# A change to a kernel

A Trainium2 kernel in raw Bass. Each change is traced through the code before it is run; then its result is given, and at the end why.

## The inputs

From the reference program:

~~~python
D_MODEL = 1024
BATCH = 1
SEQ = 4096
DEPTH = 1
CHUNK = 64
D_MIX = D_MODEL
SB_HEADS = 8
SB_HEAD_DIM = 64
SB_WIDTH = SB_HEADS * SB_HEAD_DIM
LRU_WIDTH = D_MIX - SB_WIDTH
LRU_BLOCKS = 8
LRU_BLOCK_W = LRU_WIDTH // LRU_BLOCKS
CONV_W = 4
RG_C = 8.0
Q_BLOCK = 128
N_GROUPS = 4
EXPERTS_PER_GROUP = 8
N_EXPERTS = N_GROUPS * EXPERTS_PER_GROUP
TOP_K_FINE = 2
D_EXPERT = 512
EPS = 1e-6
IN_COLS = 3 * SB_WIDTH + 2 * LRU_WIDTH
kernel_name = "hymba_stickbreak_rglru_hiermoe"
_drawn_inputs = setup_inputs
def setup_inputs(seed: int = 0) -> dict:
    key = jax.random.key(seed)
    ks = jax.random.split(key, 24)
    f32 = jnp.float32
    nrm = lambda k, shp, fan: jax.random.normal(k, shp, f32) * (fan ** -0.5)
    u_dec = jax.random.uniform(ks[10], (LRU_WIDTH,), f32, 0.9, 0.999)
    a0 = u_dec ** (1.0 / RG_C)
    lam = jnp.log(a0) - jnp.log1p(-a0)
    return {
        "x": jax.random.normal(ks[0], (BATCH, SEQ, D_MODEL), f32),
        "norm1_g": 1.0 + 0.05 * jax.random.normal(ks[1], (D_MODEL,), f32),
        "w_in": nrm(ks[2], (D_MODEL, IN_COLS), D_MODEL),
        "conv_w": nrm(ks[3], (CONV_W, LRU_WIDTH), CONV_W),
        "conv_b": 0.02 * jax.random.normal(ks[4], (LRU_WIDTH,), f32),
        "w_rgate": nrm(ks[5], (LRU_BLOCKS, LRU_BLOCK_W, LRU_BLOCK_W), LRU_BLOCK_W),
        "b_rgate": 0.02 * jax.random.normal(ks[6], (LRU_WIDTH,), f32),
        "w_igate": nrm(ks[7], (LRU_BLOCKS, LRU_BLOCK_W, LRU_BLOCK_W), LRU_BLOCK_W),
        "b_igate": 0.02 * jax.random.normal(ks[8], (LRU_WIDTH,), f32),
        "lam": lam,
        "sb_norm_g": 1.0 + 0.05 * jax.random.normal(ks[9], (SB_WIDTH,), f32),
        "lru_norm_g": 1.0 + 0.05 * jax.random.normal(ks[11], (LRU_WIDTH,), f32),
        "w_out": nrm(ks[12], (D_MIX, D_MODEL), D_MIX),
        "norm2_g": 1.0 + 0.05 * jax.random.normal(ks[13], (D_MODEL,), f32),
        "w_group": nrm(ks[14], (D_MODEL, N_GROUPS), D_MODEL),
        "b_group": 0.01 * jax.random.normal(ks[15], (N_GROUPS,), f32),
        "w_fine": nrm(ks[16], (D_MODEL, N_EXPERTS), D_MODEL),
        "b_fine": 0.01 * jax.random.normal(ks[17], (N_EXPERTS,), f32),
        "w_e_gate": nrm(ks[18], (N_EXPERTS, D_MODEL, D_EXPERT), D_MODEL),
        "w_e_up": nrm(ks[19], (N_EXPERTS, D_MODEL, D_EXPERT), D_MODEL),
        "w_e_down": nrm(ks[20], (N_EXPERTS, D_EXPERT, D_MODEL), D_EXPERT),
        "final_g": 1.0 + 0.05 * jax.random.normal(ks[21], (D_MODEL,), f32),
    }
def setup_inputs(seed=0):
    import zlib
    import numpy as np
    out = dict(_drawn_inputs(seed))
    spreads = {}
    factors = {'b_rgate': 6.326, 'b_igate': 5.089, 'b_group': 58.7, 'b_fine': 5.428}
    for name, (base, spread) in spreads.items():
        noise = np.random.default_rng([zlib.crc32(name.encode()), seed]).standard_normal(out[name].shape)
        drawn = base * np.exp(spread * noise) if base else spread * noise
        out[name] = __import__('jax').numpy.asarray(drawn.astype(out[name].dtype))
    for name, factor in factors.items():
        out[name] = (out[name] * factor).astype(out[name].dtype)
    return out
~~~

## The kernel

This version passes the check below. Parts that the changes do not touch are left out, as marked.

~~~python
from contextlib import ExitStack
import numpy as np
import concourse.bass as bass
from concourse import mybir
F32 = mybir.dt.float32
F32R = mybir.dt.float32r
BF16 = mybir.dt.bfloat16
I32 = mybir.dt.int32
U32 = mybir.dt.uint32
ALU = mybir.AluOpType
ACT = mybir.ActivationFunctionType
AX = mybir.AxisListType
P = 128
D = 1024
S = 4096
DC = D // P
GT = 512
NG = S // GT
TT = GT // P
NT = S // P
HD = 64
W_SB = 512
W_LRU = 512
NP = W_SB // P
MIX_TOP = 229344
NL = W_LRU // P
# ... lines 27 to 32 left out
DE = 512
FC = DE // P
# ... lines 35 to 37 left out
MATRICES = 3
WM = D * DE // P
LEAD = 2
PIECES = 4
# ... lines 42 to 46 left out
    def sem(name):
        held.append(nc.alloc_semaphore(name))
        return held[-1]
# ... lines 50 to 57 left out
def hold(engine, k, semaphore, value):
    engine.wait_ge(semaphore, value)
    engine.sem_inc(k.passed, 1)
def f32(ap):
    return ap.bitcast(F32)
class Constants:
    def __init__(self, nc, k, io, sem):
        self.nc, self.k, self.io = nc, k, io
        self.filled, self.selected, self.loaded = sem("c_filled"), sem("c_selected"), sem("c_loaded")
# ... lines 67 to 83 left out
    def load_others(self, sp):
        k, io = self.k, self.io
        with self.nc.allow_non_contiguous_dma(reason="parameters of a few KB, once"):
            col = lambda v: v.rearrange("(c p) -> p c", p=P)
            for dst, src in ((k.g_mix[:, 0:NP], io.sb_norm_g), (k.g_mix[:, NP:2 * NP], io.lru_norm_g),
                             (k.conv_b, io.conv_b), (k.b_r, io.b_rgate), (k.b_i, io.b_igate), (k.lam, io.lam)):
                sp.dma_start(dst[:], col(src)).then_inc(self.loaded, 16)
            sp.dma_start(k.conv_w[:], io.conv_w.rearrange("t (c p) -> p t c", p=P)).then_inc(self.loaded, 16)
        for dst, src in ((k.b_router[:, 0:NGRP], io.b_group), (k.b_router[:, NGRP:], io.b_fine)):
            sp.dma_start(dst, src.unsqueeze(0).partition_broadcast(P)).then_inc(self.loaded, 16)
class NormedGroups:
    def __init__(self, nc, k, io, sb, ps, sem, tag):
        self.nc, self.k, self.io = nc, k, io
# ... lines 97 to 104 left out
        self.x_loaded = [sem(f"{tag}x_loaded{t}") for t in range(TT)]
# ... lines 106 to 112 left out
    def load(self, sp, G):
        for t in range(TT):
            sp.dma_start(self.x[:, t, :], self.io.x[bass.ds(G * GT + t * P, P), :]).then_inc(self.x_loaded[t], 16)
# ... lines 116 to 118 left out
    def norm(self, act, G):
        nc = self.nc
        for t in range(TT):
            act.wait_ge(self.x_loaded[t], G * 16 + 16)
            if t > 0:
                act.wait_ge(self.squared, G * TT + t)
            nc.scalar.activation(self.junk[:], self.x[:, t, :], ACT.Square,
                                 accum_out=self.sumsq[:, t:t + 1]).then_inc(self.squared, 1)
        act.wait_ge(self.squared, G * TT + TT)
# ... lines 128 to 164 left out
    def await_first(self, pe, G):
        pe.wait_ge(self.x_scaled, G * TT + TT)
# ... lines 167 to 176 left out
class RawWeights:
    def __init__(self, nc, src, cols, raw, sem, tag, depth=2):
        self.nc, self.src, self.raw, self.depth = nc, src, raw, depth
        self.arrived = [sem(f"{tag}w_arrived{i}") for i in range(depth)]
    def load(self, sp, c):
        i = c % self.depth
        sp.dma_start(self.raw[:, i, :], self.src[c * P:(c + 1) * P, :]).then_inc(self.arrived[i], 16)
class SplitWeights:
    def __init__(self, nc, src, cols, sb, sem, tag, gain=None, ahead=None):
# ... lines 186 to 188 left out
        self.source = ahead or RawWeights(nc, src, cols, sb(tag + "w_raw", [P, 2, cols]), sem, tag)
# ... lines 190 to 192 left out
    def load(self, sp, chunks=range(DC)):
        for c in chunks:
            if c >= self.depth:
                sp.wait_ge(self.low_ready, c - self.depth + 1)
            self.source.load(sp, c)
    def factor(self, c):
        return 1.0 if self.gain is None else self.gain[:, c:c + 1]
    def high(self, act, chunks=range(DC)):
        for c in chunks:
# ... lines 202 to 204 left out
    def low(self, dve, chunks=range(DC)):
        for c in chunks:
# ... lines 207 to 219 left out
class StoredGroups:
    def __init__(self, nc, io, hi, lo, early, banks, sem):
        self.nc, self.io, self.hi, self.lo, self.early, self.banks = nc, io, hi, lo, early, banks
# ... lines 223 to 225 left out
    def load(self, sp, G, first, last, dst_hi, dst_lo, loaded):
        for dst, src in ((dst_hi, self.io.u_hi), (dst_lo, self.io.u_lo)):
            rows = src[first * P:last * P, G * GT:(G + 1) * GT].rearrange("(c p) s -> p c s", p=P)
            sp.dma_start(f32(dst), rows).then_inc(loaded, 16)
    def load_early(self, sp, G):
        self.load(sp, G, 0, 5, self.early[:, :, 0, :], self.early[:, :, 1, :], self.early_loaded)
    def load_sixth(self, sp, G):
        self.load(sp, G, 5, 6, self.sixth[:, 0:1, :], self.sixth[:, 1:2, :], self.sixth_loaded)
    def load_odd(self, sp, G):
        self.load(sp, G, 0, 6, self.hi[:, 0:6, :], self.lo[:, 0:6, :], self.odd_loaded)
    def load_tail(self, sp, G):
        self.load(sp, G, 6, DC, self.hi[:, 6:DC, :], self.lo[:, 6:DC, :], self.tail_loaded)
# ... lines 238 to 250 left out
    def product(self, pe, odd, bank, weights, col, chunks, first=0, last=DC - 1):
        for c in chunks:
            hi, lo = self.chunk(odd, c)
            for n, (w, u) in enumerate(((weights.hi, hi), (weights.hi, lo), (weights.lo, hi))):
# ... lines 255 to 265 left out
def qkv(nc, k, io, ug, const, next_weights, groups):
    with ExitStack() as outer:
        sb, ps, sem = alloc(nc, outer)
        weights = SplitWeights(nc, io.w_in[:, 0:3 * W_SB], 3 * W_SB, sb, sem, "qkv_", gain=k.g_norm1)
        with ExitStack() as ctx:
            sb, ps, sem = alloc(nc, ctx)
            out = [ps(f"qkv_out{i}", [P, GT]) for i in range(4)]
            dv_tr = ps("qkv_dv_tr", [P, 2, 2, TT, HD])
            st_hi = [sb(f"qkv_st_hi{i}", [P, GT], F32R) for i in range(4)]
            st_lo = [sb(f"qkv_st_lo{i}", [P, GT], F32R) for i in range(4)]
            v = sb("qkv_v", [P, NP, GT + 1])
            dv = sb("qkv_dv", [P, NP, GT])
# ... lines 278 to 281 left out
            v_zeroed = sem("qkv_v_zeroed")
            dv_ready = sem("qkv_dv_ready")
# ... lines 284 to 294 stand in the diff
                pe.wait_ge(dv_staged, G * NP + j + 2)
            def pe_dv(pe, G, j):
                for jj in (j, j + 1):
                    for b in range(TT):
                        for half in range(2):
                            lanes = slice(half * HD, (half + 1) * HD)
# ... lines 301 to 303 left out
            def pe_group(pe, G, last, lead=LEAD):
                pe.wait_ge(qk_low, G * 8 + lead)
                ug.leading_products(pe, G, out[:lead], weights, [2 * W_SB + j * P for j in range(lead)], v_done)
                for j in range(lead, NP):
                    pe.wait_ge(qk_low, G * 8 + j + 1)
                    ug.product(pe, G, out[j], weights, 2 * W_SB + j * P, range(DC)).then_inc(v_done, 1)
                for j in range(NP):
                    pe.wait_ge(v_copied, G * NP + j + 1)
# ... lines 312 to 317 left out
                for j in range(NP):
                    pe.wait_ge(qk_low, G * 8 + j + 5)
                    if j < NP - 1:
# ... lines 321 to 335 left out
            def _(pe):
                hold(pe, k, const.selected, 1)
                hold(pe, k, ug.x_scaled, TT)
                hold(pe, k, ug.lo_ready, 2)
                ug.transpose(pe, 0, 0)
                pe_group(pe, 0, False, NP)
# ... lines 342 to 344 left out
            def split_high(act, G, m):
                act.wait_ge(qk_done, G * 8 + m + 1)
                act.wait_ge(qk_stored[m % 4], G * 64 + (m // 4) * 32 + 32)
                nc.scalar.activation(st_hi[m % 4][:], out[m % 4][:], ACT.Copy).then_inc(qk_high, 1)
            def stage_dv(act, G, j):
                act.wait_ge(dv_transposed, G * NP + j + NP + 1)
                act.wait_ge(dv_stored[j % 2], G * 32 + (j // 2) * 16 + 16)
# ... lines 352 to 354 left out
            def act_group(act, G, first, last):
                if not first:
                    ug.high(act, G, range(2, DC))
                for j in range(NP):
                    act.wait_ge(v_done, G * NP + j + 1)
                    act.wait_ge(v_carried, G * NP + j + 1)
# ... lines 361 to 386 left out
            def dve_group(dve, G, first, last):
                if not first:
                    ug.low(dve, G, range(2, DC))
                for j in range(NP):
                    dve.wait_ge(v_copied, G * NP + j + 1)
                    dve.wait_ge(dv_transposed, G * NP + j + 1)
                    nc.vector.tensor_tensor(dv[:, j, :], v[:, j, 0:GT], v[:, j, 1:GT + 1],
                                            ALU.subtract).then_inc(dv_ready, 1)
                    nc.vector.tensor_copy(k.v_last[:, bass.ds(G * TT + j * NT, TT)], v[:, j, P::P])
                    dve.wait_ge(dv_ready, G * NP + j + 1)
# ... lines 397 to 405 left out
            def _(dve):
                nc.vector.memset(v[:], 0.0).then_inc(v_zeroed, 1)
                dve.wait_ge(v_zeroed, 1)
                dve.sem_inc(v_carried, NP)
                dve.sem_inc(ug.lo_ready, 2)
                dve.sem_inc(qk_low, 4)
                dve.sem_inc(dv_transposed, NP)
# ... lines 413 to 422 left out
            def store_qk(sp, G, m):
                dst_hi, dst_lo = (io.q_hi, io.q_lo) if m < 4 else (io.k_hi, io.k_lo)
                hold(sp, k, qk_low, G * 8 + m + 5)
                rows = slice((m % 4) * P, (m % 4 + 1) * P)
                sp.dma_start(dst_hi[rows, bass.ds(G * GT, GT)], f32(st_hi[m % 4][:])).then_inc(qk_stored[m % 4], 16)
                sp.dma_start(dst_lo[rows, bass.ds(G * GT, GT)], f32(st_lo[m % 4][:])).then_inc(qk_stored[m % 4], 16)
            def store_dv(sp, G, j):
                hold(sp, k, dv_staged, G * NP + j + 3)
                dst = io.dv[bass.ds(G * GT, GT), j * P:(j + 1) * P].rearrange("(b p) c -> p b c", p=P)
                sp.dma_start(dst, st_dv[j % 2][:].rearrange("p (b c) -> p b c", b=TT)).then_inc(dv_stored[j % 2], 16)
# ... lines 433 to 435 left out
            def store_rows(sp, G):
                hold(sp, k, ug.lo_ready, G * DC + DC + 2)
                for dst, src in ((io.u_hi, ug.hi), (io.u_lo, ug.lo)):
                    rows = dst[:, bass.ds(G * GT, GT)].rearrange("(c p) s -> p c s", p=P)
                    sp.dma_start(rows, f32(src[:])).then_inc(u_stored, 16)
            def sp_group(sp, G, last):
# ... lines 442 to 447 left out
                for m in range(8):
                    store_qk(sp, G, m)
                    if 0 < m <= NP:
                        store_dv(sp, G, m - 1)
            @block.sync
            def _(sp):
                for s in qk_stored:
                    sp.sem_inc(s, 32)
                for s in dv_stored:
                    sp.sem_inc(s, 16)
                ug.load(sp, 0)
                const.load_gain(sp)
                weights.load(sp)
                const.load_others(sp)
                for c in range(2):
                    next_weights.load(sp, c)
                with sp.Fori(0, NG - 1) as G:
                    sp_group(sp, G, False)
# ... lines 466 to 475 stand in the diff
        weights = SplitWeights(nc, io.w_in[:, 3 * W_SB:], 2 * W_LRU, sb, sem, "lru_", gain=k.g_norm1, ahead=ahead)
# ... lines 477 to 480 left out
        with ExitStack() as ctx:
# ... lines 482 to 514 left out
            m_ready = sem("lru_m_ready")
            in_ready = sem("lru_in_ready")
# ... lines 517 to 523 stand in the diff
                return slice(half * HD, (half + 1) * HD)
            def sp_stores(sp, G):
                for j in range(NL):
                    sp.wait_ge(out_ready, G * NL + j + NL + 1)
                    sp.dma_start(io.mix_t[W_SB + j * P:W_SB + (j + 1) * P, G * GT:(G + 1) * GT],
                                 sq[:, j, :]).then_inc(stored[j], 16)
            @block.sync
            def _(sp):
                for s in stored:
                    sp.sem_inc(s, 16)
                weights.load(sp, range(2, 4))
                groups.load_sixth(sp, 0)
                groups.load_tail(sp, 0)
                weights.load(sp, range(4, DC))
                for n, src in enumerate((io.w_rgate, io.w_igate)):
                    for half in range(2):
                        lanes = slice(64 * half, 64 * half + 64)
                        sp.dma_start(gates[lanes, n, :, :],
# ... lines 542 to 547 stand in the diff
                for G in range(NG):
                    if 0 < G < NG - 1:
# ... lines 550 to 556 left out
                        sp_stores(sp, G - 1)
                    if G < NG - 1:
# ... lines 559 to 566 stand in the diff
                pe.wait_ge(xc_ready, G * NL + j + 1)
                hold(pe, k, r_ready, G * NL + j + 1)
# ... lines 569 to 650 left out
            @block.scalar
            def _(act):
# ... lines 653 to 658 stand in the diff
                act_group(act, NG - 1, False, True)
            def convolve(dve, G, blocks):
                for j in blocks:
# ... lines 662 to 665 left out
                    for n, tap in enumerate(range(H - 1, -1, -1)):
# ... lines 667 to 728 left out
            def _(dve):
# ... lines 730 to 739 left out
                nc.vector.memset(state[:], 0.0).then_inc(zeroed, 1)
                dve.wait_ge(zeroed, 2)
# ... lines 742 to 747 stand in the diff
                dve_group(dve, NG - 1, False, True)
                factors(dve, NG - 1)
                recurrence(dve, NG - 1)
            @block.gpsimd
            def _(pool):
                with pool.Fori(0, NG) as G:
                    for j in range(NL):
                        pool.wait_ge(a_ready, G * NL + j + 1)
                        pool.wait_ge(stored[j], G * 16 + 16)
# ... lines 757 to 761 left out
def mix_rows(G, t):
    rows = {0: NG - 1, NG - 1: 0}.get(G, G) if isinstance(G, int) else G
# ... lines 764 to 766 left out
def attention(nc, k, io, next_weights):
# ... lines 768 to 772 left out
    with ExitStack() as ctx:
        sb, ps, sem = alloc(nc, ctx)
        k_hi, k_lo, q_hi, q_lo = (([main[:, g * GT:(g + 1) * GT] for g in range(NG - 1)] + [k.chunk[:, i, :]])
                                  for i, main in enumerate(sb("att_" + n, [P, S - GT], F32R, ROW) for n in ("k_hi", "k_lo", "q_hi", "q_lo")))
# ... lines 777 to 779 left out
        R = sb("att_R", [P, 3, TT, 2, GT + 2])
        RT = sb("att_RT", [P, 4, TT, 2, 2, HD])
        stage = sb("att_stage", [P, 2, GT])
        z = [ps(f"att_z{i}", [P, 2 * GT]) for i in range(2)]
        rt = ps("att_rt", [P, 2, TT, 2, HD])
# ... lines 785 to 792 left out
        PAIRED = 8 * sum(c < G for G, c in units)
        rt_done = [sem(f"att_rt_done{h}") for h in range(2)]
# ... lines 795 to 801 stand in the diff
            G, c = units[step % K // 4]
            return G, c, step % 4
        def bank_of(G):
            return (NG - 1 - G) % 2
        def load_pair(sp, hp, g, pairs):
            cols = slice(g * GT, (g + 1) * GT)
            for dst, src in pairs:
                sp.dma_start(f32(dst[g]), src[bass.ds(hp * P, P), cols]).then_inc(chunk_loaded[g], 16)
        def load_queries(sp, hp, g):
            load_pair(sp, hp, g, ((q_hi, io.q_hi), (q_lo, io.q_lo)))
        def load_values(sp, hp, g):
            cols = slice(g * GT, (g + 1) * GT)
            sp.dma_start(dv[:, g * TT:(g + 1) * TT, :], io.dv[cols, bass.ds(hp * P, P)].rearrange("(t p) c -> p t c", p=P)
# ... lines 815 to 818 left out
        def store_results(sp, hp, G):
            hold(sp, k, out_copied, 2 + hp * NG + (NG - 1 - G) + 1)
            sp.dma_start(io.mix_t[bass.ds(hp * P, P), G * GT:(G + 1) * GT],
                         stage[:, bank_of(G), :]).then_inc(stored[bank_of(G)], 16)
        @block.sync
        def _(sp):
            for s in stored:
                sp.sem_inc(s, 16)
            load_values(sp, 0, NG - 1)
# ... lines 828 to 833 stand in the diff
                    load_keys(sp, hp, g)
# ... lines 835 to 838 left out
            store_results(sp, NP - 1, NG - 1)
            sp.wait_ge(stored[0], 16 * ((NP - 1) * NG // 2 + 2))
            for t in range(2):
                load_mix(sp, k, io, 0, t)
            for c in range(next_weights.depth):
# ... lines 844 to 851 stand in the diff
            return s * P if c == G else 0
        def scores(pe, hp, step):
# ... lines 854 to 857 left out
            for t in (step, step + 1):
                qt = t % 4
                width = keys_of(c, G, qt)
                rows = slice(qt * P, (qt + 1) * P)
                pe.wait_ge(stay_ready, hp * K + t + 1)
                for n, (a, b) in enumerate(((q_hi, k_hi), (q_lo, k_hi), (q_hi, k_lo))):
                    for h in range(2):
                        lanes = slice(h * HD, (h + 1) * HD)
# ... lines 866 to 869 left out
        def transposes(pe, hp, step):
# ... lines 871 to 874 left out
            for h in range(2):
                for qt in range(query_start(c, G, s) // P, TT):
                    for half in range(2):
                        lanes = slice(half * HD, (half + 1) * HD)
                        last = nc.tensor.transpose(rt[:, half, qt, h, :], R[lanes, n % 3, qt, h, s * P:(s + 1) * P],
                                                   k.ident[lanes, lanes])
                        if h == 1 and qt == TT - 1:
                            last.then_inc(rt_done[half], 1)
        def values(pe, hp, step):
# ... lines 884 to 890 left out
            for h in range(2):
                sums = out[bank_of(G)][h * HD:(h + 1) * HD, first * P:GT].rearrange("p (t q) -> p t q", q=P)
                last = nc.tensor.matmul(sums, dv[:, c * TT + s, h * HD:(h + 1) * HD],
# ... lines 894 to 906 left out
        def over_heads(engine, pair):
            for i in range(-SCORE_LEAD // 2, 0):
                pair(engine, 0, i, K)
            for hp in range(NP):
                for i in range(K // 2):
                    pair(engine, hp, i, 2 * K if hp < NP - 1 else K)
# ... lines 913 to 972 left out
        def results(dve, hp, step):
# ... lines 974 to 978 left out
            dve.wait_ge(stored[bank_of(G)], hp * 16 * (NG // 2) + 16 * (j // 2) + 16)
            tiles = lambda ap: ap.rearrange("p (t q) -> p t q", q=P)
            last_values = k.v_last[:, bass.ds(hp * NT + G * TT, TT)].unsqueeze(2).to_broadcast([P, TT, P])
# ... lines 982 to 1003 left out
            over_heads(dve, dve_pair)
# ... lines 1005 to 1010 stand in the diff
    nc.tensor.matmul(out, k.rest[:], both, start=True, stop=False)
# ... lines 1012 to 1016 left out
def pair_ranks(dve, nc, k, prefix, h, prefix_done, last=False):
# ... lines 1018 to 1024 left out
    first = k.first[:, :, tokens]
# ... lines 1026 to 1029 left out
    for c, sign in enumerate((LATER, -LATER)):
# ... lines 1031 to 1043 left out
def scatter_codes(pool, k, io, code, place):
    for c in range(TOPK):
# ... lines 1046 to 1051 stand in the diff
        weights = SplitWeights(nc, io.w_out, D, sb, sem, "mix_", gain=k.g_mix, ahead=raw_weights)
        with ExitStack() as ctx:
            sb, ps, sem = alloc(nc, ctx)
            RING = 4
# ... lines 1056 to 1061 left out
            hi = sb("mix_hi", [P, RING, DC, P], F32R, ROW)
            lo = sb("mix_lo", [P, RING, DC, P], F32R, ROW)
# ... lines 1064 to 1066 left out
            x = sb("mix_x", [P, RING, D])
            h = sb("mix_h", [P, RING, D])
            u2 = nc.alloc_sbuf_tensor_at("mix_u2", [P, RING, D], F32, offset=MIX_TOP - 8 * D * 4)
# ... lines 1070 to 1088 left out
            x_loaded = [sem(f"mix_x_loaded{i}") for i in range(RING)]
# ... lines 1090 to 1104 left out
            u2_ready = sem("mix_u2_ready")
            u2_transposed = sem("mix_u2_transposed")
# ... lines 1107 to 1113 stand in the diff
                with engine.Fori(1, NG - 1) as G:
                    group(engine, G, False, False)
                group(engine, NG - 1, False, True)
            def load_x(sp, G, t):
                sp.dma_start(x[:, t, :], io.x[mix_rows(G, t), :]).then_inc(x_loaded[t], 16)
            def load(sp, G, t):
                load_mix(sp, k, io, G, t)
                load_x(sp, G, t)
            def sp_group(sp, G, first, last):
                for t in range(RING):
                    T = G * RING + t
                    hold(sp, k, h_ready, T * 2 + 4)
                    if not last:
                        load(sp, G + 1, t)
                    hold(sp, k, u2_ready, T + 2)
                    sp.dma_start(io.h[mix_rows(G, t), :], h[:, t, :]).then_inc(stored[t], 16)
                    sp.dma_start(io.u2[mix_rows(G, t), :], u2[:, t, :]).then_inc(stored[t], 16)
            @block.sync
            def _(sp):
                for s in stored:
                    sp.sem_inc(s, 32)
                load_x(sp, 0, 0)
                weights.load(sp, range(weights.depth, weights.depth + 2))
                load_x(sp, 0, 1)
                weights.load(sp, range(weights.depth + 2, DC))
                sp.dma_start(g_norm2[:], io.norm2_g.unsqueeze(0).partition_broadcast(P)).then_inc(params, 16)
                with nc.allow_non_contiguous_dma(reason="router weights, once"):
# ... lines 1141 to 1146 stand in the diff
                sp.dma_start(io.table.rearrange("(p a n) one -> p a (n one)", p=P, n=P),
                             k.g_dist[:].unsqueeze(1).to_broadcast([P, NE * S // (P * P), P])).then_inc(k.table_cleared, 16)
                sp_group(sp, 0, True, False)
                with sp.Fori(1, NG - 2) as G:
                    sp_group(sp, G, False, False)
# ... lines 1152 to 1162 stand in the diff
                def link(instruction):
                    count[0] += 1
# ... lines 1165 to 1197 left out
            def pool_group(pool, G, first, last):
                for t in range(RING):
                    T = G * RING + t
# ... lines 1201 to 1216 left out
            def _(pool):
                nc.gpsimd.iota(iota_i[:], pattern=[[1, P]], base=0, channel_multiplier=0).then_inc(iota_made, 1)
                nc.gpsimd.memset(k.g_dist[:], 0.0).then_inc(cleared, 1)
                for block, rows in ((slice(0, TT), NG - 1), (slice(TT, NT - TT), 1), (slice(NT - TT, NT), 0)):
# ... lines 1221 to 1224 left out
            def pe_transposes(pe, T, t):
                for c in range(DC):
                    for half in range(2):
                        lanes = slice(half * HD, (half + 1) * HD)
# ... lines 1229 to 1244 left out
            def pe_first_tile(pe):
                pe.wait_ge(lo_ready, 1)
                for half in range(2):
                    for n in range(2):
                        pe.wait_ge((half_ready, h_ready)[half], n + 1)
                    for c in range(half * NP, half * NP + NP):
                        pe.wait_ge(weights.low_ready, c + 1)
                        for n in range(2):
                            for m, (a, w) in enumerate(((hi, weights.hi), (lo, weights.hi), (hi, weights.lo))):
                                end = nc.tensor.matmul(half_out[half][n][:], a[:, 0, c, :], w[:, c, n * GT:(n + 1) * GT],
                                                       start=(c == half * NP and m == 0),
                                                       stop=(c == half * NP + NP - 1 and m == 2))
                            if c == half * NP + NP - 1:
# ... lines 1258 to 1260 left out
            def pe_group(pe, G, first, last):
                for t in range(RING):
                    T = G * RING + t
# ... lines 1264 to 1268 left out
                    for half in range(2):
                        for n in range(2):
                            pe.wait_ge((half_ready, h_ready)[half], T * 2 + n + 1)
                            for c in range(half * NP, half * NP + NP):
                                for m, (a, w) in enumerate(((hi, weights.hi), (lo, weights.hi), (hi, weights.lo))):
                                    if (half, n, c, m) == (0, 1, NP - 1, 2):
# ... lines 1275 to 1278 left out
                                    end = nc.tensor.matmul(half_out[half][n][:], a[:, t, c, :],
                                                           w[:, c, n * GT:(n + 1) * GT],
                                                           start=(c == half * NP and m == 0),
                                                           stop=(c == half * NP + NP - 1 and m == 2))
                            end.then_inc((first_done, second_done)[half], 1)
                        if half == 0:
                            pe_transposes(pe, T - 1, (t - 1) % RING)
                    if first and t == 1:
                        pe.wait_ge(router_ready, 1)
                    pe_logits(pe, T - 1, (t - 1) % RING)
# ... lines 1289 to 1292 left out
            def _(pe):
# ... lines 1294 to 1297 left out
                pe_transposes(pe, NT - 1, RING - 1)
                pe_logits(pe, NT - 1, RING - 1)
# ... lines 1300 to 1302 left out
            def act_hi(act, G, t):
                T = G * RING + t
# ... lines 1305 to 1307 left out
            def act_squares(act, G, t):
                T = G * RING + t
# ... lines 1310 to 1318 left out
            def act_group(act, G, first, last):
                for t in range(RING):
                    T = G * RING + t
                    act.wait_ge(sums_done, T + 3)
                    act.wait_ge(rinv_ready, T + 1)
                    nc.scalar.activation(rms[:], sums[:], ACT.Sqrt, scale=1.0 / W_SB, bias=k.eps[:]).then_inc(rms_ready, 1)
                    if t < RING - 1:
# ... lines 1326 to 1331 stand in the diff
                    act.wait_ge(rms2_ready, T + 1)
                    act.wait_ge(squared, T + 1)
# ... lines 1334 to 1338 left out
            def _(act):
# ... lines 1340 to 1345 left out
                act_u2_t(act, NT - 1, RING - 1)
            def dve_low(dve, G, t):
                T = G * RING + t
# ... lines 1349 to 1354 left out
            def dve_group(dve, G, first, last):
                for t in range(RING):
                    T = G * RING + t
# ... lines 1358 to 1362 left out
                    dve.wait_ge(stored[t], G * 32 + 32)
                    for n in range(2):
                        cols = slice(n * GT, (n + 1) * GT)
# ... lines 1366 to 1368 left out
                    if t < RING - 1:
# ... lines 1370 to 1372 left out
                    for n in range(2):
                        cols = slice(n * GT, (n + 1) * GT)
                        dve.wait_ge(second_done, T * 2 + n + 1 + 2 * RING)
# ... lines 1376 to 1378 left out
                    if not (first and t == 0):
                        dve_logits(dve, T - 1, (t - 1) % RING)
# ... lines 1381 to 1404 left out
            def _(dve):
                for s, start in ((sums_done, 2), (sq2_ready, 2), (rms_ready, 1), (rinv_ready, 1), (second_done, 2 * RING),
# ... lines 1407 to 1414 left out
                dve_logits(dve, NT - 1, RING - 1)
                dve.wait_ge(select_step, (NH - 1) * SELECT_STEPS + 1)
                select(dve, NH - 1, 1)
class ExpertWeights:
    def __init__(self, nc, k, io, sb, sem):
        self.nc, self.k = nc, k
        self.src = [io.w_e_gate, io.w_e_up, io.w_e_down]
        self.chunks = [DC, DC, FC]
        self.raw = k.ew_raw
        sb("ew_raw_room", [P, MATRICES, WM])
        self.hi = sb("ew_hi", [P, MATRICES, WM], F32R, ROW)
        self.lo = sb("ew_lo", [P, MATRICES, WM], F32R, ROW)
        self.loaded = k.ew_loaded
        self.high_ready = [sem(f"ew_high_ready{m}") for m in range(MATRICES)]
        self.low_ready = [sem(f"ew_low_ready{m}") for m in range(MATRICES)]
    def load(self, sp, e, matrices=range(MATRICES)):
        for m in matrices:
            if not isinstance(e, int):
                hold(sp, self.k, self.low_ready[m], e * PIECES)
            elif e > 0:
                sp.wait_ge(self.low_ready[m], e * PIECES)
# ... lines 1436 to 1442 stand in the diff
    def low(self, engine, m, e, pieces=range(PIECES)):
        for i in pieces:
            cols = slice(i * WM // PIECES, (i + 1) * WM // PIECES)
            engine.wait_ge(self.high_ready[m], e * PIECES + i + 1)
            engine.tensor_tensor(self.lo[:, m, cols], self.raw[:, m, cols], f32(self.hi[:, m, cols]),
                                 ALU.subtract).then_inc(self.low_ready[m], 1)
    def passes(self, a_hi, a_lo, m, chunks, col):
        row = WM // self.chunks[m]
# ... lines 1451 to 1456 stand in the diff
        small = lambda name, *shape: sb("rt_" + name, [P, NT, *shape])
# ... lines 1458 to 1464 left out
        met, tile_facts, begun = sb("rt_met", [P, 3, NE]), sb("rt_tile_facts", [P, 2]), sb("rt_begun", [P, 1])
# ... lines 1466 to 1476 left out
        weights = k.weights
# ... lines 1478 to 1483 stand in the diff
            pool.wait_ge(k.ranked, NH)
# ... lines 1485 to 1487 left out
            pool.indirect_dma_start(out=codes[:], out_offset=None, in_=io.table.rearrange("(r n) one -> r (n one)", n=P),
# ... lines 1489 to 1500 stand in the diff
        @block.tensor
# ... lines 1502 to 1514 left out
        def _(dve):
# ... lines 1516 to 1563 left out
            for i, table in enumerate((k.tile_expert, k.tile_last)):
# ... lines 1565 to 1568 left out
def experts(nc, k, io):
    with ExitStack() as ctx:
        sb, ps, sem = alloc(nc, ctx)
        weights = k.weights
# ... lines 1573 to 1582 left out
        h_hi, h_lo = sb("ex_h_hi", [P, FC, P], F32R, ROW), sb("ex_h_lo", [P, FC, P], F32R, ROW)
# ... lines 1584 to 1590 left out
        gathered = k.x_gathered
# ... lines 1592 to 1606 left out
        def tiles(engine):
            return engine.value_load(k.tile_count[0:1, 0:1], min_val=NE, max_val=MAX_TILES)
        def expert(engine, T):
            return engine.value_load(k.tile_expert[0:1, bass.ds(T, 1)], min_val=0, max_val=NE - 1)
        def last_tile(engine, T):
# ... lines 1612 to 1620 stand in the diff
        @block.gpsimd
        def _(pool):
            def x_index(T):
                nc.gpsimd.tensor_copy(index["x"][:], k.ids[:, 0, bass.ds(T, 1)]).then_inc(index_ready, 1)
            def gather_x():
                pool.indirect_dma_start(out=xg[:], out_offset=None, in_=io.u2,
                                        in_offset=bass.IndirectOffsetOnAxis(ap=index["x"][:], axis=0)).then_inc(gathered, 16)
# ... lines 1628 to 1648 left out
            def free_out(T):
                if not isinstance(T, int):
# ... lines 1651 to 1655 left out
                nc.gpsimd.tensor_copy(index["first"][:], k.ids[:, 1, bass.ds(T, 1)]).then_inc(first_index_ready, 1)
# ... lines 1657 to 1696 left out
        def transpose_x(pe):
            for c in range(DC):
                for half in range(2):
                    lanes = slice(half * HD, (half + 1) * HD)
# ... lines 1701 to 1704 left out
        def gate_product(pe, T, e, turning):
            pe.wait_ge(weights.high_ready[0], e * PIECES + PIECES)
            for n, (a, x, w) in enumerate(weights.passes(x_hi, x_lo, 0, range(DC), 0)):
# ... lines 1708 to 1710 left out
                if n == 2 * DC:
                    pe.wait_ge(weights.low_ready[0], e * PIECES + PIECES)
                if n == 3 * DC - 1:
                    if turning:
                        pe.wait_ge(hidden_ready, T)
                    pe.wait_ge(gathered, T * 16 + 32)
                last = nc.tensor.matmul(gate[:], x, w, start=(n == 0), stop=(n == 3 * DC - 1))
            last.then_inc(gate_done, 1)
        def up_product(pe, e):
            pe.wait_ge(weights.high_ready[1], e * PIECES + PIECES)
            for n, (a, x, w) in enumerate(weights.passes(x_hi, x_lo, 1, range(DC), 0)):
                if n == 2 * DC:
                    pe.wait_ge(weights.low_ready[1], e * PIECES + PIECES)
# ... lines 1724 to 1733 left out
        def down_product(pe, T, e):
            pe.wait_ge(weights.high_ready[2], e * PIECES + PIECES)
            for n in range(2):
                pe.wait_ge(y_ready[n], T)
                for i, (a, h, w) in enumerate(weights.passes(h_hi, h_lo, 2, range(FC), n * GT)):
# ... lines 1739 to 1743 left out
                    if n == 0 and i == 2 * FC:
                        pe.wait_ge(weights.low_ready[2], e * PIECES + PIECES)
# ... lines 1746 to 1845 left out
        def add_results(dve, T):
# ... lines 1847 to 1849 left out
            for n in range(2):
                cols = slice(n * GT, (n + 1) * GT)
# ... lines 1852 to 1919 left out
        sb, ps, sem = alloc(nc, ctx)
        k.weights = ExpertWeights(nc, k, io, sb, sem)
# ... lines 1922 to 1927 left out
def build(nc, io):
    scratch = lambda name, shape, dt=F32: nc.dram_tensor("s_" + name, shape, dt, kind="Internal").ap()
    io.q_hi, io.q_lo = scratch("q_hi", [W_SB, S]), scratch("q_lo", [W_SB, S])
    io.k_hi, io.k_lo = scratch("k_hi", [W_SB, S]), scratch("k_lo", [W_SB, S])
    io.dv = scratch("dv", [S, W_SB])
    io.u_hi, io.u_lo = scratch("u_hi", [D, S]), scratch("u_lo", [D, S])
    io.mix_t = scratch("mix_t", [D, S])
    io.h = scratch("h", [S, D])
    io.u2 = scratch("u2", [S, D])
    io.table = scratch("table", [NE * S, 1])
    io.weight_table = scratch("weight_table", [P * P, 1])
    with ExitStack() as ctx:
        sb, ps, sem = alloc(nc, ctx)
# ... lines 1941 to 1946 stand in the diff
        k.weights_stored, k.weight_gathered = sem("weights_stored"), sem("weight_gathered")
# ... lines 1948 to 1956 left out
        k.v_last = sb("v_last", [P, NP * NT])
        k.eps = sb("eps", [P, 1])
        k.mix_raw_loaded = [sem(f"mix_raw_loaded{i}") for i in range(TT)]
# ... lines 1960 to 1978 left out
        k.logits = sb("logits", [P, TT * (NGRP + NE)])
        k.iota = sb("iota", [P, P])
        k.g_dist, k.dist = sb("g_dist", [P, NT * NGRP]), sb("dist", [P, NT])
        k.first = sb("first", [P, TOPK, NT])
# ... lines 1983 to 1989 left out
        k.last_code, k.last_place = sb("last_code", [P, TOPK, PT]), sb("last_place", [P, TOPK, PT], I32)
# ... lines 1991 to 1996 stand in the diff
        routed_experts(nc, k, io)
INPUTS = ["x", "norm1_g", "w_in", "conv_w", "conv_b", "w_rgate", "b_rgate", "w_igate", "b_igate", "lam",
          "sb_norm_g", "lru_norm_g", "w_out", "norm2_g", "w_group", "b_group", "w_fine", "b_fine",
          "w_e_gate", "w_e_up", "w_e_down", "final_g"]
# ... lines 2001 to 2004 left out
    io, arrays = Names(), {}
# ... lines 2006 to 2012 left out
        io.__dict__[name] = ap
    io.out = nc.dram_tensor("out", (batch * S, D), F32, kind="ExternalOutput").ap()
# ... lines 2015 to 2017 left out
~~~

## The check

Each version is built for the chip and then run in the instruction-level simulator with its race detector on. The run must end, and the outputs must be finite and agree with the reference within bounds. A version can fail by a data race, a semaphore race, a deadlock, NaN or inf, wrong values, a read of memory that it has not written, or a refusal by the build. The simulator fills memory that was never written with NaN and refuses most reads of bytes that still belong to an earlier tile.

## Change 1, to the kernel above

~~~diff
--- before.py
+++ after.py
@@ -284,11 +284,11 @@
             v_carried = sem("qkv_v_carried")
             dv_transposed = sem("qkv_dv_transposed")
             dv_staged = sem("qkv_dv_staged")
-            dv_stored = [sem(f"qkv_dv_stored{i}") for i in range(2)]
+            dv_stored = k.dv_stored
             qk_done = sem("qkv_qk_done")
             qk_high = sem("qkv_qk_high")
             qk_low = sem("qkv_qk_low")
-            qk_stored = [sem(f"qkv_qk_stored{i}") for i in range(4)]
+            qk_stored = k.qk_stored
             block = ctx.enter_context(nc.Block())
             def await_dv(pe, G, j):
                 pe.wait_ge(dv_ready, G * NP + j + 2)
@@ -466,10 +466,11 @@
                 sp_group(sp, NG - 1, True)
                 sp.wait_ge(const.loaded, 9 * 16)
                 sp.wait_ge(u_stored, 32 * NG)
-                for s in qk_stored:
-                    sp.wait_ge(s, 32 * (2 * NG + 1))
-                for s in dv_stored:
-                    sp.wait_ge(s, 16 * (2 * NG + 1))
+def projections_stored(engine, k):
+    for s in k.qk_stored:
+        engine.wait_ge(s, 32 * (2 * NG + 1))
+    for s in k.dv_stored:
+        engine.wait_ge(s, 16 * (2 * NG + 1))
 def lru(nc, k, io, ahead, groups):
     with ExitStack() as outer:
         sb, ps, sem = alloc(nc, outer)
@@ -517,7 +518,7 @@
             h_ready = sem("lru_h_ready")
             state_ready = sem("lru_state_ready")
             out_ready = sem("lru_out_ready")
-            stored = [sem(f"lru_stored{j}") for j in range(NL)]
+            stored = k.lru_stored
             zeroed = sem("lru_zeroed")
             block = ctx.enter_context(nc.Block())
             def half_of(half):
@@ -542,6 +543,7 @@
                                      src.rearrange("(j half) c d -> half c j d", half=2)[half]).then_inc(gates_loaded, 16)
                 groups.load_odd(sp, 1)
                 sp.wait_ge(weights.low_ready, DC)
+                projections_stored(sp, k)
                 last_group = slice((NG - 1) * GT, NG * GT)
                 for i, src in enumerate((io.k_hi, io.k_lo, io.q_hi, io.q_lo)):
                     sp.dma_start(f32(k.chunk[:, i, :]), src[0:P, last_group]).then_inc(k.chunk_loaded, 16)
@@ -559,8 +561,6 @@
                         sp.wait_ge(tail_used, G + 1)
                         groups.load_tail(sp, G + 1)
                 sp_stores(sp, NG - 1)
-                for s in stored:
-                    sp.wait_ge(s, 16 * (NG + 1))
             def pe_gates(pe, G, j):
                 if j == 0:
                     pe.wait_ge(gates_loaded, 64)
@@ -653,6 +653,7 @@
                 weights.high(act)
                 act.wait_ge(step, 2)
                 nc.scalar.activation(e[:], relu[:], ACT.Exp, scale=-1.0).then_inc(exp_ready, 1)
+                projections_stored(act, k)
                 act_group(act, 0, True, False)
                 with act.Fori(1, NG - 1) as G:
                     act_group(act, G, False, False)
@@ -742,6 +743,7 @@
                 dve.sem_inc(x_carried, NL)
                 dve.sem_inc(state_ready, NL)
                 dve_slope(dve)
+                projections_stored(dve, k)
                 dve_group(dve, 0, True, False)
                 with dve.Fori(1, NG - 1) as G:
                     dve_group(dve, G, False, False)
@@ -795,7 +797,7 @@
         rt_copied = sem("att_rt_copied")
         av_done = sem("att_av_done")
         out_copied = sem("att_out_copied")
-        stored = [sem(f"att_stored{i}") for i in range(2)]
+        stored = k.att_stored
         LOADS = 5
         block = ctx.enter_context(nc.Block())
         def unit_of(step):
@@ -828,6 +830,8 @@
             for g in range(NG - 2, -1, -1):
                 load_keys(sp, 0, g)
                 load_queries(sp, 0, g)
+            for s in k.lru_stored:
+                sp.wait_ge(s, 16 * (NG + 1))
             with sp.Fori(1, NP) as hp:
                 for g in range(NG - 1, -1, -1):
                     hold(sp, k, av_done, 4 + (hp - 1) * K + 4 * (units.index((g, g)) + (4 if g == 0 else 1)))
@@ -844,8 +848,6 @@
                 next_weights.load(sp, c)
             for g in range(NG - 2, -1, -1):
                 store_results(sp, NP - 1, g)
-            for s in stored:
-                sp.wait_ge(s, 16 * (NP * NG // 2 + 1))
         def keys_of(c, G, qt):
             return (qt + 1) * P if c == G else GT
         def query_start(c, G, s):
@@ -1005,6 +1007,15 @@
 PT = 2
 NH = NT // PT
 RANK_STEPS = 9
+def load_first_expert(sp, k, io, pieces):
+    for p in pieces:
+        if p >= 2:
+            sp.wait_ge(k.ew_loaded[(p - 2) // PIECES], 16 * ((p - 2) % PIECES + 1))
+        m, i = p // PIECES, p % PIECES
+        src, chunks = ((io.w_e_gate, DC), (io.w_e_up, DC), (io.w_e_down, FC))[m]
+        some = slice(i * chunks // PIECES, (i + 1) * chunks // PIECES)
+        sp.dma_start(k.ew_raw[:, m, :].rearrange("p (c n) -> p c n", c=chunks)[:, some, :],
+                     src[0:1].rearrange("e (c p) n -> p (e c) n", p=P)[:, some, :]).then_inc(k.ew_loaded[m], 16)
 def pair_prefix(pe, nc, k, prefix):
     both = k.both[:].rearrange("p (t e) -> p t e", e=NE)
     out = prefix.rearrange("p (t e) -> p t e", e=NE)
@@ -1046,6 +1057,9 @@
         for t in range(PT):
             pool.indirect_dma_start(out=io.table, out_offset=bass.IndirectOffsetOnAxis(ap=place[:, c, t:t + 1], axis=0),
                                     in_=code[:, c, t:t + 1], in_offset=None).then_inc(k.table_scattered, 16)
+def attention_stored(engine, k):
+    for s in k.att_stored:
+        engine.wait_ge(s, 16 * (NP * NG // 2 + 1))
 def mix(nc, k, io, raw_weights):
     with ExitStack() as outer:
         sb, ps, sem = alloc(nc, outer)
@@ -1107,7 +1121,7 @@
             u2_t_ready = sem("mix_u2_t_ready")
             logits_done = sem("mix_logits_done")
             logits_ready = sem("mix_logits_ready")
-            stored = [sem(f"mix_stored{i}") for i in range(RING)]
+            stored = k.mix_stored
             block = ctx.enter_context(nc.Block())
             def groups(engine, group):
                 group(engine, 0, True, False)
@@ -1141,6 +1155,7 @@
                     sp.dma_start(g_router[:], io.norm2_g.rearrange("(c p) -> p c", p=P)).then_inc(params, 16)
                     sp.dma_start(w_router[:, :, 0:NGRP], io.w_group.rearrange("(c p) n -> p c n", p=P)).then_inc(params, 16)
                     sp.dma_start(w_router[:, :, NGRP:], io.w_fine.rearrange("(c p) n -> p c n", p=P)).then_inc(params, 16)
+                attention_stored(sp, k)
                 for t in range(2, RING):
                     load(sp, 0, t)
                 sp.wait_ge(cleared, 1)
@@ -1152,11 +1167,7 @@
                 sp_group(sp, NG - 2, False, False)
                 sp_group(sp, NG - 1, False, True)
                 sp.wait_ge(second_done, 2 * RING + 2 * NT)
-                for m, src in enumerate((io.w_e_gate, io.w_e_up)):
-                    sp.dma_start(k.ew_raw[:, m, :].rearrange("p (c n) -> p c n", c=DC),
-                                 src[0:1].rearrange("e (c p) n -> p (e c) n", p=P)).then_inc(k.ew_loaded[m], 16)
-                for s in stored:
-                    sp.wait_ge(s, 32 * (NG + 1))
+                load_first_expert(sp, k, io, range(2))
             def select(dve, h, part):
                 count = [0]
                 V = nc.vector
@@ -1326,6 +1337,8 @@
                         act_inputs(act, G, t + 1)
                     elif not last:
                         act_inputs(act, G + 1, 0)
+                    if first and t == 1:
+                        attention_stored(act, k)
                     if not (first and t == 0):
                         act_u2_t(act, T - 1, (t - 1) % RING)
                     act.wait_ge(h_ready, T * 2 + 4)
@@ -1436,7 +1449,7 @@
             one = self.src[m][bass.ds(e, 1)].rearrange("e (c p) n -> p (e c) n", p=P)
             sp.dma_start(self.raw[:, m, :].rearrange("p (c n) -> p c n", c=self.chunks[m]), one).then_inc(self.loaded[m], 16)
     def high(self, act, m, e):
-        act.wait_ge(self.loaded[m], e * 16 + 16)
+        act.wait_ge(self.loaded[m], (e + PIECES) * 16)
         for i in range(PIECES):
             cols = slice(i * WM // PIECES, (i + 1) * WM // PIECES)
             self.nc.scalar.activation(self.hi[:, m, cols], self.raw[:, m, cols], ACT.Copy).then_inc(self.high_ready[m], 1)
@@ -1451,6 +1464,9 @@
         for a, w in ((a_hi, self.hi), (a_lo, self.hi), (a_hi, self.lo)):
             for c in chunks:
                 yield a, a[:, c, :], w[:, m, c * row + col:c * row + col + GT]
+def rows_stored(engine, k):
+    for s in k.mix_stored:
+        engine.wait_ge(s, 32 * (NG + 1))
 def route(nc, k, io):
     with ExitStack() as ctx:
         sb, ps, sem = alloc(nc, ctx)
@@ -1478,6 +1494,7 @@
         block = ctx.enter_context(nc.Block())
         @block.gpsimd
         def _(pool):
+            rows_stored(pool, k)
             nc.gpsimd.iota(lane_i[:], pattern=[[0, 1]], base=0, channel_multiplier=1).then_inc(iota_ready, 1)
             nc.gpsimd.memset(ones_e[:], 1.0).then_inc(iota_ready, 1)
             nc.gpsimd.memset(k.by_code[:], 0.0).then_inc(iota_ready, 1)
@@ -1489,12 +1506,15 @@
                                     in_offset=bass.IndirectOffsetOnAxis(ap=row_i[:], axis=0)).then_inc(codes_loaded, 16)
         @block.sync
         def _(sp):
+            load_first_expert(sp, k, io, range(2, 2 * PIECES))
             sp.wait_ge(by_code_ready, 1)
             to = io.weight_table.rearrange("(p f t) one -> p f (t one)", p=P, t=NT)
             for block, rows in ((slice(0, TT), NT - TT), (slice(TT, NT - TT), TT), (slice(NT - TT, NT), 0)):
                 sp.dma_start(to[:, :, rows:rows + block.stop - block.start], k.by_code[:, :, block]).then_inc(k.weights_stored, 16)
+            load_first_expert(sp, k, io, range(2 * PIECES, 2 * PIECES + 2))
         @block.scalar
         def _(act):
+            rows_stored(act, k)
             nc.scalar.activation(g_exp[:].rearrange("p t n -> p (t n)"), k.g_dist[:], ACT.Exp).then_inc(g_exp_ready, 1)
             nc.scalar.activation(ratio[:], k.dist[:], ACT.Exp).then_inc(ratio_ready, 1)
             weights.high(act, 0, 0)
@@ -1612,9 +1632,8 @@
             return engine.to_reg(engine.value_load(k.tile_last[0:1, bass.ds(T, 1)], min_val=0, max_val=1))
         @block.sync
         def _(sp):
+            load_first_expert(sp, k, io, range(2 * PIECES + 2, MATRICES * PIECES))
             sp.dma_start(g_final[:], io.final_g.unsqueeze(0).partition_broadcast(P)).then_inc(params, 16)
-            sp.wait_ge(gathered, 16)
-            weights.load(sp, 0, (2,))
             weights.load(sp, 1)
             with sp.Fori(2, NE) as e:
                 weights.load(sp, e)
@@ -1941,6 +1960,8 @@
         k = Names()
         k.passed = sem("passed")
         k.x_gathered = sem("x_gathered")
+        k.qk_stored, k.dv_stored = [sem(f"qk_stored{i}") for i in range(4)], [sem(f"dv_stored{i}") for i in range(2)]
+        k.lru_stored, k.att_stored = [sem(f"lru_stored{j}") for j in range(NL)], [sem(f"att_stored{i}") for i in range(2)]
         k.table_cleared, k.table_scattered = sem("table_cleared"), sem("table_scattered")
         k.scattered = sem("scattered")
         k.rank_step, k.ranked = sem("rank_step"), sem("ranked")
@@ -1991,6 +2012,7 @@
         k.tile_expert, k.tile_last = sb("tile_expert", [1, WIDE], I32), sb("tile_last", [1, WIDE], I32)
         k.ids = sb("ids", [P, 4, WIDE], I32)
         k.tile_count = sb("tile_count", [1, 2], I32)
+        k.mix_stored = [sem(f"mix_stored{i}") for i in range(TT)]
         k.ew_loaded = [sem(f"ew_loaded{m}") for m in range(MATRICES)]
         k.ew_raw = nc.alloc_sbuf_tensor_at("ew_raw", [P, MATRICES, WM], F32, offset=-(-nc.sbuf_base // 32) * 32)
         mix(nc, k, io, out_weights)
~~~

### Trace

1. Hunks in order.
- qkv: `dv_stored`, `qk_stored` become `k.` semaphores; the final waits move into `projections_stored`.
- lru: `stored = k.lru_stored`; sync calls `projections_stored` before the `k.chunk` loads; scalar and vector call it before group 0; the final `lru_stored` waits go.
- attention: `k.att_stored`; sync waits on `lru_stored` after the first pair's loads; the final waits go.
- `load_first_expert` added: 12 pieces into `k.ew_raw`, counted on `k.ew_loaded[m]`.
- mix: `k.mix_stored`; `attention_stored` in sync and scalar; the two whole-matrix loads become `range(2)`; the final waits go.
- `high` waits for `(e + PIECES) * 16`.
- route: `rows_stored` on gpsimd and scalar, and pieces 2 to 9 on sync. experts: pieces 10 and 11; the `gathered` wait and `weights.load(sp, 0, (2,))` go.
- build: the new semaphores are created.

2. Who creates the new names before use? `k.qk_stored`, `k.dv_stored`, `k.lru_stored` and `k.att_stored` come just after `k.x_gathered`, ahead of the phases; `k.mix_stored` precedes `mix(nc, k, io, out_weights)`. TT = RING = 4, so `stored[t]` indexes 0 to 3. Names and lengths agree.

3. Final counts. Each `qk_stored[i]` starts at 32; two values of m per group add 64, over NG = 8: 32 + 512 = 544 = 32·17. Each `dv_stored[i]`: 16 + 8·2·16 = 272 = 16·17. `lru_stored[j]`: 16 + 8·16 = 144 = 16·9. `att_stored[i]`: 16 + 4·4·16 = 272 = 16·(4·8/2 + 1). `mix_stored[t]`: 32 + 8·32 = 288 = 32·9. All are totals, so each wait requires every increment.

4. Are the DRAM readers still ordered after the deferred stores? The lru sync queue reads `io.k_hi` and its companions after `projections_stored(sp, k)`. The attention reads of q, k and dv are issued by the same engine later, so they inherit that wait. `mix_t` rows from lru are read by `load_mix` in attention after the `lru_stored` waits. For the attention rows, `sp.wait_ge(stored[0], 16 * ((NP - 1) * NG // 2 + 2))` is 16·14: 16 initial, 12 stores of the first three pairs, and the first bank-0 store of the last pair. The other bank-0 stores are issued only after that wait. Only group NG-1 of the last pair is needed for mix group 0, because `mix_rows` maps 0 to NG-1; tiles 2 and 3 and later groups are loaded after `attention_stored(sp, k)`. The `u2` gather on gpsimd follows `rows_stored(pool, k)`. These orders hold.

5. SBUF reuse under unfinished stores. The qkv staging tiles can be overlaid by lru tiles; scalar and vector wait before their groups, but `weights.load`, `load_sixth`, `load_tail`, the gate loads and `weights.high` run earlier. In attention only sync waits for `lru_stored`, and after its first loads; `sq` is the source of those stores, while scalar and vector writes to tiles such as `R` carry no printed wait on them. The allocation order and addresses of `sq` and of the lru tiles are left out, so no overlap can be shown. A race here is possible and not established.

6. Expert weight bytes. m = 0: chunks = 8, so piece i covers chunks 2i and 2i+1; m = 2: chunks = 4, one chunk each. The four pieces cover the matrix. Calls cover 0–1, 2–7, 8–9 and 10–11, each once. Totals: 64 per matrix, then 16 per later expert; `high` waits 64 for e = 0 and 80 for e = 1. Expert 1's load waits `low_ready[m] >= 4`, which follows `high`, which follows all four pieces. So the data consumers are safe.

7. Does m = 2 arrive too early, with the `gathered` wait gone? Pieces 8 and 9 follow `sp.wait_ge(by_code_ready, 1)`, and gpsimd's memset of `by_code` comes after `rows_stored`. `sb("ew_raw_room", ...)` reserves the room once the phase allocates. Pieces 2 to 7 touch only m = 0 and m = 1, which the old code also loaded after the same `second_done` wait and before its row-store waits. Nothing is lost there.

8. What do the throttling waits in `load_first_expert` count? Pieces 0 and 1 have `p < 2`, so both start with no wait between them, each adding 16 to `ew_loaded[0]`. Piece 2 executes `sp.wait_ge(k.ew_loaded[0], 16 * (0 % 4 + 1))`, that is 16, while up to 32 is coming from two DMAs in flight. Piece 1's 16 can meet it, or a mix of both DMAs' engine increments. The Trainium skill's DMA page says completion is not FIFO per issuing engine, and that two DMAs in flight sharing one semaphore let such a wait pass before the first has landed; it asks for one semaphore per in-flight slot.

9. Does anything order pieces 0 and 1 before that wait? Between them stands only the end of mix and the start of route on sync; no printed wait on `ew_loaded[0]` comes first, and an end-of-block barrier of engines does not retire these two DMAs, which sync issued. Piece 3 then waits 32 with piece 2 also pending, so pieces 0, 1 and 2 offer up to 48. Piece 4 waits 48 with piece 3 pending. Piece 5 waits 64, the total, which is exact. Piece 6 waits `ew_loaded[1] >= 16` with pieces 4 and 5 in flight, and the pattern repeats for m = 1 and m = 2.

10. Is it harmless? For values, yes: a wrongly released wait only starts another piece into separate columns, and `high` waits 64. Yet it is exactly a wait that different increments can meet, and the check has a detector for that. By contrast the surrounding code gives each slot its own semaphore (`RawWeights.arrived[i]`, `x_loaded[t]`, `qk_stored[m % 4]`) or waits for the sum of all increments.

11. Deadlock: every wait in `load_first_expert` names pieces already issued by the same engine; piece 8's wait is on `ew_loaded[1] >= 48`, from pieces 4 to 6. `rows_stored` depends on stores already queued. No cycle appears.

12. Weighing: the ambiguous intermediate waits on `ew_loaded`, first at piece 2 in route, are present on every schedule. The SBUF overlays of step 5 are possible but undecided, and would be met earlier. Values should agree. The forecast is a semaphore race on `ew_loaded[0]`; the remaining doubt is whether the detector treats same-queue DMA increments as ordered.

Verdict before the run: it fails with a semaphore race (chance of passing: 36 in 100).

### Result

The version failed with a semaphore race.

~~~text
SemaphoreRace: SP (I-32901) waits for semaphore $136 ew_loaded0 >= 16, which can be met by SP (I-30220) (incremented it to 16) and also by SP (I-30221) (incremented it to 32): on hardware the wait may pass after either.
~~~

## Trying a fix

Step 8 found it: I-32901 is piece 2's wait for `ew_loaded0 >= 16`; I-30220 and I-30221 are pieces 0 and 1. The repair waits before each even piece for everything issued, so counts are exact and two pieces still fly together, without changing `high`'s totals.

~~~diff
--- before.py
+++ after.py
@@ -1010,6 +1010,6 @@
 def load_first_expert(sp, k, io, pieces):
     for p in pieces:
-        if p >= 2:
-            sp.wait_ge(k.ew_loaded[(p - 2) // PIECES], 16 * ((p - 2) % PIECES + 1))
+        if p >= 2 and p % 2 == 0:
+            sp.wait_ge(k.ew_loaded[(p - 1) // PIECES], 16 * ((p - 1) % PIECES + 1))
         m, i = p // PIECES, p % PIECES
         src, chunks = ((io.w_e_gate, DC), (io.w_e_up, DC), (io.w_e_down, FC))[m]
~~~

Pieces 2, 4, 6, 8 and 10 now wait for 32, 64, 32, 64 and 32, each the sum of all increments issued on that semaphore. Every call range starts even, so no pair is split. `high` still waits for 64, and every wait names issued pieces, so no deadlock is added. The remaining risk is a data race in route or experts that the first message hid, such as an SBUF overlay under unfinished stores. Chance of passing: 77 in 100.

The patched version passed the check.

The run confirms the counts of 32, 64, 32, 64 and 32 and shows no hidden race or deadlock in the simulator; the patched version was not run on a chip. The patch cures the fault. It gives up the rolling overlap: a next piece can no longer start when only one of two has landed, since each pair waits for both earlier pieces. The deferred store waits of the change stay.

## Why change 1 failed

The deciding rule is the Trainium skill's DMA page: two DMAs in flight together, with no order between them, must not share a semaphore on which a count short of the sum of their increments is awaited. Before the change one whole-matrix DMA fed each `ew_loaded[m]` for expert 0, and `high` waited for its full 16.

A chip would likely get right values: the early wait only releases a load into separate columns of `k.ew_raw`, and `high` waited for the full total. The throttle would be loose.

The trace in hindsight. Steps 8 and 9 decided it, and their counts hold, among them the exact 64 at piece 5. Step 10's harmless values agree with the code: `high` waits (0 + 4)·16 = 64.

Step 5 rested on left-out addresses; the patched version passes with nothing altered there, so its overlay doubt closes for the simulator. Step 12's doubt is settled too: the detector does not treat these same-queue DMA increments as ordered.

To carry over. When one large DMA is split into throttled pieces, check for each intermediate wait that every increment it does not count is ordered after the wait, or after the increments that it counts. Two pieces in flight together have no such order: they need two semaphores, or a wait for both before the next pair.
